# A change to a kernel

A Trainium2 kernel in Tile. Each change is traced through the code before it is run; then its result is given, and at the end why.

## The inputs

From the reference program:

~~~python
D_MODEL = 1024
BATCH = 1
SEQ = 1024
DEPTH = 2
GRID_W = 64
CTX_LEN = 256
HEAD = 64
D_RWKV = D_MODEL // 2
H_RWKV = D_RWKV // HEAD
D_CONV = D_MODEL // 4
D_FOUR = D_MODEL - D_RWKV - D_CONV
FOUR_GROUP = 64
G_FOUR = D_FOUR // FOUR_GROUP
LORA_W = 64
LORA_A = 64
LORA_G = 128
D_RWKV_IN = 3 * D_RWKV + 2 * LORA_W + 2 * LORA_A + LORA_G
RWKV_SPLITS = (D_RWKV, 2 * D_RWKV, 3 * D_RWKV, 3 * D_RWKV + LORA_W, 3 * D_RWKV + 2 * LORA_W,
               3 * D_RWKV + 2 * LORA_W + LORA_A, 3 * D_RWKV + 2 * LORA_W + 2 * LORA_A)
D_IN = D_RWKV_IN + 3 * D_CONV + D_FOUR
CONV_W = 3
N_GROUPS = 4
EXPERTS_PER_GROUP = 8
N_EXPERTS = N_GROUPS * EXPERTS_PER_GROUP
TOP_K = 2
D_EXPERT = D_MODEL // 2
MOE_BLOCK = 128
RMS_EPS = 1e-6
GN_EPS = 64e-5
kernel_name = "hybrid_rwkv7_shortconv_fourier_hmoe_dit"
_drawn_inputs = setup_inputs
def setup_inputs(seed: int = 0) -> dict:
    key = jax.random.key(seed)
    k = jax.random.split(key, 32)
    f32 = jnp.float32
    L, D = DEPTH, D_MODEL
    def nrm(i, shape, s):
        return jax.random.normal(k[i], shape, f32) * s
    return {
        "x": nrm(0, (BATCH, SEQ, D), 1.0),
        "c": nrm(1, (BATCH, D), 1.0),
        "ctx": nrm(2, (BATCH, CTX_LEN, D), 1.0),
        "c_ctx": nrm(3, (D,), 1.0),
        "ada_w": nrm(4, (L, D, 6 * D), 0.5 * D ** -0.5),
        "ada_b": nrm(5, (L, 6 * D), 0.02),
        "norm1_g": 1.0 + nrm(6, (L, D), 0.05),
        "norm2_g": 1.0 + nrm(7, (L, D), 0.05),
        "w_in": nrm(8, (L, D, D_IN), D ** -0.5),
        "mu_shift": jax.random.uniform(k[9], (L, D_RWKV_IN), f32),
        "decay_w0": jax.random.uniform(k[10], (L, 2, D_RWKV), f32, -6.0, -1.0),
        "decay_w2": nrm(11, (L, 2, LORA_W, D_RWKV), 0.5 * LORA_W ** -0.5),
        "iclr_a0": nrm(12, (L, 2, D_RWKV), 0.1),
        "iclr_a2": nrm(13, (L, 2, LORA_A, D_RWKV), 0.5 * LORA_A ** -0.5),
        "gate_g2": nrm(14, (L, LORA_G, D_RWKV), LORA_G ** -0.5),
        "k_k": 0.85 + nrm(15, (L, D_RWKV), 0.05),
        "k_a": 1.0 + nrm(16, (L, D_RWKV), 0.05),
        "r_k": nrm(17, (L, H_RWKV, HEAD), 0.1),
        "gn_w": 1.0 + nrm(18, (L, D_RWKV), 0.05),
        "gn_b": nrm(19, (L, D_RWKV), 0.02),
        "conv_w": nrm(20, (L, CONV_W, D_CONV), 0.5),
        "conv_gain": 1.0 + nrm(21, (L, D_CONV), 0.05),
        "four_gain": 1.0 + nrm(22, (L, D_FOUR), 0.05),
        "w_out": nrm(23, (L, D, D), D ** -0.5),
        "router_g_w": nrm(24, (L, D, N_GROUPS), D ** -0.5),
        "router_g_b": nrm(25, (L, N_GROUPS), 0.01),
        "router_e_w": nrm(26, (L, D, N_EXPERTS), D ** -0.5),
        "router_e_b": nrm(27, (L, N_EXPERTS), 0.01),
        "exp_gate": nrm(28, (L, N_EXPERTS, D, D_EXPERT), D ** -0.5),
        "exp_up": nrm(29, (L, N_EXPERTS, D, D_EXPERT), D ** -0.5),
        "exp_down": nrm(30, (L, N_EXPERTS, D_EXPERT, D), D_EXPERT ** -0.5),
        "final_g": 1.0 + nrm(31, (D,), 0.05),
    }
def setup_inputs(seed=0):
    import zlib
    import numpy as np
    out = dict(_drawn_inputs(seed))
    spreads = {}
    factors = {'decay_w2': 4.782,
     'iclr_a0': 5.141,
     'k_a': 2.698,
     'gn_w': 4.719,
     'gn_b': 7.865,
     'conv_gain': 3.537,
     'four_gain': 3.595,
     'router_g_b': 20.278,
     'router_e_b': 21.201,
     'norm2_g': 2.686}
    for name, (base, spread) in spreads.items():
        noise = np.random.default_rng([zlib.crc32(name.encode()), seed]).standard_normal(out[name].shape)
        drawn = base * np.exp(spread * noise) if base else spread * noise
        out[name] = __import__('jax').numpy.asarray(drawn.astype(out[name].dtype))
    for name, factor in factors.items():
        out[name] = (out[name] * factor).astype(out[name].dtype)
    return out
~~~

## The kernel

This version passes the check below. Parts that the changes do not touch are left out, as marked.

~~~python
import math
import numpy as np
import concourse.bass as bass
import concourse.tile as tile
import concourse.bacc as bacc
from concourse import mybir
F32 = mybir.dt.float32
F32R = mybir.dt.float32r
I32 = mybir.dt.int32
U32 = mybir.dt.uint32
AF = mybir.ActivationFunctionType
OP = mybir.AluOpType
AX = mybir.AxisListType
PSUM = bass.MemoryType.PSUM
DRAM = bass.MemoryType.DRAM
P = 128
D = 1024
L = 1024
LC = 256
T = L + LC
NT = T // P
KD = D // P
DEPTH = 2
# ... lines 24 to 27 left out
C = 64
# ... lines 29 to 34 left out
NL, NH, NW, N2 = 14, 16, 9, 4
PS1 = 3
HT, HC = T // 2, NCH // 2
Q = 32 * C + 32
U_ = 2 * Q
VOFF = {}
_o = 0
for _n, _w in (("g1", 8), ("mu", 15), ("w0", 8), ("a0", 8), ("kk", 4), ("ka", 4), ("rk", 4), ("gnw", 4),
               ("gnb", 4), ("cw", 6), ("cg", 2), ("fg", 2), ("g2", 8), ("ab", 48)):
    VOFF[_n] = (_o, _w)
    _o += _w
NV = _o
class K:
    def __init__(self, tc, a):
        self.tc, self.nc, self.a = tc, tc.nc, a
    def vec(self, n, i=0, w=None):
        o, ww = VOFF[n]
        return self.vt[:, o + i:o + i + (w or 1)]
    def ld(self, shape, dt):
        return self.sp.tile(shape, dt, name="ld", bufs=NL)
    def hl(self, shape, dt):
        return self.sp.tile(shape, dt, name="hl", bufs=NH)
    def wk(self, shape, dt):
        return self.sb.tile(shape, dt, name="wk", bufs=NW)
    def split(self, hi, lo, src, eng=None):
        nc = self.nc
        nc.scalar.activation(hi, src, AF.Copy)
        (eng or nc.vector).tensor_tensor(lo, src, hi.bitcast(F32), op=OP.subtract)
    def consts(self, pool):
        nc, a = self.nc, self.a
        self.ident = pool.tile([P, P], F32, name="ident")
        nc.sync.dma_start(self.ident, a["ident"])
# ... lines 67 to 80 left out
        self.mc = pool.tile([P, 16, 2], F32, name="mc")
        self.tri = pool.tile([P, P], F32, name="tri")
        nc.sync.dma_start(self.tri, a["tri"])
        self.tid = pool.tile([P, 2, NT], F32, name="tid")
        nc.sync.dma_start(self.tid[:, 0], a["tokid"])
        nc.vector.tensor_scalar(self.tid[:, 1], self.tid[:, 0], float(T + 1), None, op0=OP.add)
        nc.vector.tensor_scalar(self.tid[:, 0], self.tid[:, 0], 1.0, None, op0=OP.add)
        self.iob = pool.tile([P, 8], F32, name="iob")
        nc.vector.tensor_scalar(self.iob, self.io[:, 0:8], -1000.0, None, op0=OP.add)
        self.cc = pool.tile([P, KD, 2], F32, name="cc")
        cr = pool.tile([P, KD, 2], F32, name="cr")
# ... lines 92 to 142 stand in the diff
        ss = sp.tile([P, 1], F32, name="nrm_ss")
        nc.scalar.activation(sq, xt, AF.Square, accum_out=ss)
        sd = sp.tile([P, 1], F32, name="nrm_sd")
        nc.scalar.activation(sd, ss, AF.Sqrt, bias=self.eps[:, 0:1], scale=1.0 / n)
        r = sp.tile([P, 1], F32, name="nrm_r")
        nc.vector.reciprocal(r, sd)
        return r
    def begin(self, l):
        tc, nc = self.tc, self.nc
        self.hp = tc.alloc_tile_pool(name="hp", bufs=1, reuse_waits="tile")
        self.hh = self.hp.tile([P, KD, T], F32R, name="hh")
        self.hl_ = self.hp.tile([P, KD, T], F32R, name="hl")
# ... lines 155 to 157 left out
        self.vt = self.vts[l]
# ... lines 159 to 162 left out
    def weights(self, l, j):
        hp = self.hp
        wr = hp.tile([P, KD, P], F32, name="wr")
        self.nc.sync.dma_start(wr, self.a["w_in"][l, j])
        wh = hp.tile([P, KD, P], F32R, name="wh", bufs=2)
        wl = hp.tile([P, KD, P], F32R, name="wl", bufs=2)
        self.split(wh, wl, wr)
        return wh, wl
    def scales(self):
        nc = self.nc
        nc.vector.scalar_tensor_tensor(self.am, self.mc[:, 8:16], 1.0,
                                       self.vec("g1", 0, 8)[:, :, None].to_broadcast([P, 8, 2]),
                                       op0=OP.add, op1=OP.mult)
    def norm1(self, t0, xs):
        nc = self.nc
        n, w = len(xs), 1 if t0 < 2 else 0
        for k in range(KD):
            ps = self.n1p.tile([P, 512], F32, name="n1ps", bufs=4)
            for i, xn in enumerate(xs):
                nc.tensor.transpose(ps[:, i * P:(i + 1) * P], xn[:, k * P:(k + 1) * P], self.ident)
            hf = self.n1.tile([P, 512], F32, name="hf", bufs=3)
            if k % 2:
                nc.scalar.activation(hf[:, :n * P], ps[:, :n * P], AF.Identity, bias=self.mc[:, k, w:w + 1],
                                     scale=self.am[:, k, w:w + 1])
            else:
                nc.vector.tensor_scalar(hf[:, :n * P], ps[:, :n * P], self.am[:, k, w:w + 1],
                                        self.mc[:, k, w:w + 1], op0=OP.mult, op1=OP.add)
            sl = slice(t0 * P, (t0 + n) * P)
            self.split(self.hh[:, k, sl], self.hl_[:, k, sl], hf[:, :n * P], nc.gpsimd if k % 4 == 3 else None)
    def start(self, x):
        nc, tc = self.nc, self.tc
        self.begin(0)
        wp = tc.alloc_tile_pool(name="ad", bufs=2, side="right", reuse_waits="tile")
# ... lines 196 to 221 stand in the diff
    def inproj(self, l, last):
        nc, tc, a = self.nc, self.tc, self.a
        t0_, ns = (2, 1) if last else (0, 2)
        tl = slice(t0_ * P, T)
        hh, hl = self.hh, self.hl_
        sp = tc.alloc_tile_pool(name="ip", bufs=1, reuse_waits="tile")
        pp = tc.alloc_tile_pool(name="ipp", bufs=1, space=PSUM, reuse_waits="tile")
# ... lines 229 to 248 left out
        def project(j, ctx=True):
            wh, wl = self.pre.pop(j) if j in self.pre else self.weights(l, j)
            out = []
            for c0, n in NCK if ctx else NCK[1:]:
                ps = pp.tile([P, 512], F32, name="pb", bufs=7 - PS1)
                for k in range(KD):
                    for i, (w, h) in enumerate(((wh, hh), (wh, hl), (wl, hh))):
                        nc.tensor.matmul(ps[:, :n], w[:, k, :], h[:, k, c0:c0 + n], start=(k == 0 and i == 0),
                                         stop=(k == KD - 1 and i == 2))
                out.append((ps[:, :n], c0, n))
            return out
        def evac(dst, pieces, scale=1.0):
            for ps, c0, n in pieces:
                nc.scalar.activation(dst[:, c0:c0 + n], ps, AF.Copy, scale=scale)
        def times(dst, pieces):
            for ps, c0, n in pieces:
                nc.vector.tensor_tensor(dst[:, c0:c0 + n], dst[:, c0:c0 + n], ps, op=OP.mult)
        def shifted(j, name, bufs=1, ctx=True):
# ... lines 267 to 279 left out
            ts = slice(0, T) if ctx else slice(LC, T)
            nc.scalar.activation(z[:, ts], z[:, ts], AF.Copy, scale=om[:, j:j + 1])
            nc.vector.scalar_tensor_tensor(z[:, ts], zs[:, ts], self.vec("mu", j), z[:, ts], op0=OP.mult, op1=OP.add)
            return z
        def norms(p, k):
# ... lines 285 to 287 left out
            for t in range(NT):
                nc.tensor.matmul(ps[:, 2 * t:2 * t + 2], sq[:, t * P:(t + 1) * P], self.hsel2, start=True, stop=True)
            inv = sp.tile([P, NT, 2], F32, name="inv", bufs=2)
            invf = inv.rearrange("q t e -> q (t e)")
            nc.scalar.activation(invf, ps[:, :2 * NT], AF.Sqrt)
# ... lines 293 to 295 left out
        def heads(p, k, inv):
            kk = sp.tile([P, T], F32, name="kk")
            for t0 in range(0, NT, 4):
                n = min(4, NT - t0)
                ps = bank()
                for t in range(n):
                    for e in range(2):
                        nc.tensor.matmul(ps[64 * e:64 * e + 64, t * P:(t + 1) * P],
                                         inv[:, t0 + t, e:e + 1].to_broadcast([P, 64]), self.ident,
                                         start=True, stop=True)
                sl = slice(t0 * P, (t0 + n) * P)
# ... lines 307 to 311 left out
        def gates(p, hf, d, lw, la):
            t0 = hf * HT
            hs = slice(64 * d, 64 * d + 64)
            sg = sp.tile([P, HC, C], F32, name="sg")
            aa = sp.tile([P, HC, C], F32, name="aa")
            for i, (w, src, dst) in enumerate(((w2, lw, sg), (a2, la, aa))):
                for q in range(2):
                    ps = bank()
                    nc.tensor.matmul(ps[:, :320], w[hs, p * P:(p + 1) * P],
                                     src[hs, t0 + 320 * q:t0 + 320 * (q + 1)], start=True, stop=True)
                    nc.scalar.activation(flat(dst)[:, 320 * q:320 * (q + 1)], ps[:, :320], AF.Tanh,
                                         bias=wah[:, i, 4 * d + p:4 * d + p + 1], scale=0.5)
                nc.vector.tensor_scalar(dst, dst, 0.5, 0.5, op0=OP.mult, op1=OP.add)
            rev = slice(None, None, -1) if d else slice(None)
# ... lines 326 to 331 left out
        def factors(p, hf, d, r, k, kk, g, kds):
            aa, E, Ei = g
            rev = slice(None, None, -1) if d else slice(None)
# ... lines 335 to 344 left out
            lo, hi = slice(0, 64), slice(64, 128)
# ... lines 346 to 361 left out
        def attn(p, hf, d, ar, bk):
# ... lines 363 to 385 left out
            for c0, n in GR:
# ... lines 387 to 389 left out
                bt = sp.tile([P, 4, P], F32, name="bt", bufs=2)
# ... lines 391 to 393 left out
        def inverse(b, eng):
# ... lines 395 to 404 left out
            xt = sp.tile([P, 32, 32], F32, name="zt")
# ... lines 406 to 443 left out
                vt = sp.tile([P, 4, 2, C], F32, name="bt", bufs=2)
# ... lines 445 to 553 left out
        cs = sp.tile([P, 256], F32, name="kk")
# ... lines 555 to 564 left out
    def fourier2(self, last, sp, pp):
        nc, a = self.nc, self.a
        ns, nt = (1, 4) if last else (2, 5)
        xcs, st = [], {}
        def first():
# ... lines 570 to 575 left out
            st["xe"] = xe = sp.tile([1, 2, 256], F32, name="xe", bufs=1)
            nc.sync.dma_start(xe[:, :ns], self.xeD[:, :ns])
            st["alt"] = sp.tile([P, 2], F32, name="alt", bufs=1)
            nc.sync.dma_start(st["alt"], a["alt_c"])
            st["altr"] = sp.tile([1, 2, P], F32, name="altr", bufs=1)
            nc.sync.dma_start(st["altr"], a["alt_r"])
        def finish(ps_u, v, m, n=2):
            d = self.sb.tile([P, 2, 256], F32, name="s2", bufs=N2)
# ... lines 584 to 599 left out
        def middle(_):
# ... lines 601 to 612 left out
            st["mid"] = mid = sp.tile([P, 2, 2], F32, name="mid", bufs=1)
            for i in range(2):
                nc.vector.tensor_scalar(mid[:, :ns, i], ps[:, :ns, i], self.vec("fg", i), None, op0=OP.mult)
        SEGS = ((LC, L, (0, 1, 2, 3), "dft_l"), (0, LC, (4,), "dft_c"))
        def loads(s, lt):
            n = len(SEGS[s][2])
            dt = self.wk([P, 2, n, P], F32)
            nc.sync.dma_start(dt, a[SEGS[s][3]][lt])
            return dt
        def rows(s, lt, dt):
            s0, N, tiles, _ = SEGS[s]
# ... lines 624 to 633 left out
            pt = pp.tile([P, 2, 2, P], F32, name="pm")
# ... lines 635 to 637 left out
            last = lt == n - 1
# ... lines 639 to 647 left out
            t0 = s0 + lt * P
# ... lines 649 to 660 left out
    def scan(self, l, last, fill=()):
        nc, a = self.nc, self.a
        sp, pp = self.sp, self.pp
# ... lines 664 to 697 left out
        def values(d, n):
            VS = (self.hl if d else self.ld)([P, 2, 2, 4, C], F32)
            VSs[d, n] = VS
            t0 = 2 * seq[d][n] * C
# ... lines 702 to 751 left out
        def readout(t):
            tk = slice(t * P, (t + 1) * P)
            bufs = [self.ld([P, 2, 512], F32) for _ in range(2)]
            y, yb = (bufs[0][:, d].rearrange("q (e p d) -> q e p d", e=2, p=4) for d in range(2))
            for d, dst in ((0, y), (1, yb)):
                nc.sync.dma_start(dst.rearrange("q e p d -> q e (p d)"), self.yD[d][:, tk].rearrange("e q x -> q e x"))
            prs, vv = (bufs[1][:, i].rearrange("q (p t) -> q p t", p=4) for i in range(2))
            nc.sync.dma_start(prs, self.prD[:, :, tk].rearrange("p q t -> q p t"))
            nc.sync.dma_start(vv, self.vT[:, :, tk].rearrange("p q t -> q p t"))
            lg = sp.tile([P, P], F32, name="lg", bufs=2)
            nc.sync.dma_start(lg, self.lgT[:, tk])
            ot = self.ld([P, KD, P], F32)
            nc.sync.dma_start(ot[:, 4:], self.oT[4:, :, tk].rearrange("k q t -> q k t"))
            o = ot[:, 0:4]
            y, yb = (v.rearrange("q e p d -> q (e p) d") for v in (y, yb))
            nc.gpsimd.tensor_tensor(y, y, yb, op=OP.add)
# ... lines 768 to 770 left out
            nc.gpsimd.tensor_tensor(y, y, mean[:, :, None].to_broadcast([P, 8, C]), op=OP.subtract)
            nc.scalar.activation(yb, y, AF.Square)
            var = sp.tile([P, 8], F32, name="var", bufs=2)
            nc.vector.tensor_reduce(var, yb, AX.X, OP.add)
# ... lines 775 to 777 left out
            for e in range(2):
                nc.vector.tensor_tensor(yn[:, :, e, :], y[:, 4 * e:4 * e + 4, :],
                                        var[:, 4 * e:4 * e + 4, None].to_broadcast([P, 4, C]), op=OP.mult)
# ... lines 781 to 785 left out
            for p in range(4):
                nc.tensor.transpose(ps[:, p, :], bufs[0][:, 1, p * P:(p + 1) * P], self.ident)
# ... lines 788 to 821 left out
    def outproj(self, l, last, xin, xmid, hx, readout, route):
        nc, a = self.nc, self.a
        sp, pp = self.sp, self.pp
        def row(src):
            return src[None, :].to_broadcast([P, D])
        w = []
        def weights():
            for k in range(KD):
                wr = self.ld([P, D], F32)
                nc.sync.dma_start(wr, a["w_out"][l, k * P:(k + 1) * P, :])
                wk = [self.hl([P, D], F32R) for _ in range(2)]
                self.split(wk[0], wk[1], wr)
                w.append(wk)
        rw = sp.tile([P, KD, 36], F32, name="rw", bufs=1)
        nc.sync.dma_start(rw, a["router_w"][l])
        rb = sp.tile([P, 36], F32, name="rb", bufs=1)
        nc.sync.dma_start(rb, a["router_b"][l][None, :].to_broadcast([P, 36]))
        def modulation(w_):
            md = self.mod[l]
            g, s, n, c = (self.ld([P, D], F32) for _ in range(4))
            for v, src in ((g, md[w_, 2 * D:3 * D]), (s, md[w_, 3 * D:4 * D]), (n, md[w_, 4 * D:5 * D]),
# ... lines 843 to 846 left out
        def project(t, ot, md):
            tk = slice(t * P, (t + 1) * P)
            oo = [self.wk([P, KD, P], F32R) for _ in range(2)]
            self.split(oo[0], oo[1], ot, nc.gpsimd)
            xt = self.ld([P, D], F32)
            nc.sync.dma_start(xt, xin[tk, :])
            m = self.wk([P, D], F32)
            for n in range(2):
                fs = slice(n * 512, (n + 1) * 512)
                ps = pp.tile([P, 512], F32, name="pA", bufs=2)
                for k in range(KD):
                    for i, (o, w_) in enumerate(((0, 0), (0, 1), (1, 0))):
                        nc.tensor.matmul(ps, oo[o][:, k, :], w[k][w_][:, fs], start=(k == 0 and i == 0),
                                         stop=(k == KD - 1 and i == 2))
                nc.vector.tensor_tensor(m[:, fs], ps, md[0][:, fs], op=OP.mult)
                nc.vector.tensor_tensor(xt[:, fs], xt[:, fs], m[:, fs], op=OP.add)
            nc.sync.dma_start(xmid[tk, :], xt)
            ss = sp.tile([P, 1], F32, name="mean", bufs=2)
            nc.scalar.activation(m, xt, AF.Square, accum_out=ss)
            r = sp.tile([P, 1], F32, name="var", bufs=2)
            nc.scalar.activation(r, ss, AF.Sqrt, bias=self.eps[:, 0:1], scale=1.0 / D)
            nc.vector.reciprocal(r, r)
            nc.vector.scalar_tensor_tensor(m, xt, r, md[2], op0=OP.mult, op1=OP.mult)
            nc.gpsimd.tensor_tensor(m, m, md[1], op=OP.add)
            nc.sync.dma_start(hx[tk, :], m)
            return m
        def logits(t, h, i):
            hT = self.wk([P, KD, P], F32)
            for k4 in range(2):
                pt = pp.tile([P, 4, P], F32, name="pU", bufs=2)
                for k in range(4):
                    kk = k4 * 4 + k
                    nc.tensor.transpose(pt[:, k, :], h[:, kk * P:(kk + 1) * P], self.ident)
                nc.scalar.activation(hT[:, k4 * 4:k4 * 4 + 4], pt, AF.Copy)
            pr = pp.tile([P, 36], F32, name="pm")
            for k in range(KD):
                nc.tensor.matmul(pr, hT[:, k, :], rw[:, k, :], start=(k == 0), stop=(k == KD - 1))
            if i == 0:
                self.lgt = sp.tile([P, 2, 36], F32, name="lgt", bufs=2)
            nc.vector.tensor_tensor(self.lgt[:, i], pr, rb, op=OP.add)
# ... lines 887 to 900 stand in the diff
            ots[t] = readout(t)
        for j, pair in enumerate(pairs):
            if j == 0 or pairs[j - 1] == (0, 1):
                md = modulation(1 if pair == (0, 1) else 0)
# ... lines 905 to 912 stand in the diff
                    if prev[2] == 1:
                        route(pairs[j - 1], self.lgt)
                prev = (t, h, i)
        logits(*prev)
        route(pairs[-1], self.lgt)
    NOV = 18
    def router(self, last, R):
        nc, a = self.nc, self.a
        sp, pp = self.sp, self.pp
        V = nc.vector
        NOV = self.NOV
        def tl(shape, name, dt=F32, bufs=1):
            return self.sb.tile([P] + shape, dt, name="rt_" + name, bufs=bufs)
        S, ids = tl([32], "S"), tl([32], "ids")
        V.memset(S, 0.0)
        V.memset(ids, 0.0)
        ra, ea = tl([2, NT, 1], "ra"), tl([2, NT, 1], "ea")
        io, tri, iob = self.io, self.tri, self.iob
        n = 2
        def bc(v, w):
            return v.to_broadcast([P, n, w])
        def onehot(vals, w, pre):
# ... lines 935 to 938 left out
            ib = iob[:, None, 0:w].to_broadcast([P, n, w])
# ... lines 940 to 944 left out
        def route(pair, lg):
# ... lines 946 to 953 left out
            V.tensor_tensor(le4, Ex.rearrange("q t (g j) -> q t j g", g=4),
                            goh[:, :, None, :].to_broadcast([P, n, 8, 4]), op=OP.mult)
# ... lines 956 to 961 left out
            for c, oh in enumerate((oh1, oh2)):
                V.tensor_tensor(M[:, c].rearrange("q t (g j) -> q t g j", g=4),
                                goh[:, :, :, None].to_broadcast([P, n, 4, 8]),
                                oh[:, :, None, :].to_broadcast([P, n, 4, 8]), op=OP.mult)
# ... lines 966 to 995 left out
            for i, t in enumerate(pair):
                V.tensor_copy(R["gate"][:, t, 0:1], den[:, i])
                V.tensor_tensor(R["gate"][:, t, 1:2], den[:, i], ed[:, i], op=OP.mult)
            for c in range(2):
                t2 = tl([n, 32], "t2", bufs=2)
                V.tensor_tensor(t2, M[:, c], io[:, None, 0:32].to_broadcast([P, n, 32]), op=OP.mult)
                e = tl([n, 1], "e", bufs=2)
                V.tensor_reduce(e, t2, AX.X, OP.add)
                for i, t in enumerate(pair):
                    V.tensor_copy(ea[:, c, t], e[:, i])
                    V.tensor_copy(ra[:, c, t], r[:, c, i])
        def rows(dst_g, dst_s, val, w):
# ... lines 1008 to 1016 left out
        def primary():
            rows(R["gat"][:, 0:NE], R["sca"][:, 0:NE], ids, 32)
        def finish():
            t0 = 2 if last else 0
            m = NT - t0
# ... lines 1022 to 1028 left out
            V.tensor_tensor(c9, cnt[:, :, None].to_broadcast([P, 32, 9]), thr[:, None, :].to_broadcast([P, 32, 9]),
# ... lines 1030 to 1038 left out
            V.tensor_copy(R["nov"], oe[0:1, 31:32])
            xq = tl([NOV, 32], "xq")
            V.tensor_tensor(xq, oe[:, None, :].to_broadcast([P, NOV, 32]),
                            io[:, 0:NOV, None].to_broadcast([P, NOV, 32]), op=OP.is_le)
            xs = tl([NOV], "xs")
            V.tensor_reduce(xs, xq, AX.X, OP.add)
            V.tensor_scalar(xs, xs, 31.0, None, op0=OP.min)
            V.tensor_copy(R["ovx"], xs[0:1, :])
            pid = pp.tile([P, NOV], F32, name="pl")
            for c in range(2):
                r, e = ra[:, c, t0:], ea[:, c, t0:]
                b9 = tl([m, 9], "b9")
                V.tensor_tensor(b9, r.to_broadcast([P, m, 9]), thr[:, None, :].to_broadcast([P, m, 9]), op=OP.is_ge)
# ... lines 1052 to 1054 left out
                V.tensor_tensor(eq, e.to_broadcast([P, m, 32]), io[:, None, 0:32].to_broadcast([P, m, 32]), op=OP.is_equal)
                V.tensor_tensor(eq, eq, os_[:, None, :].to_broadcast([P, m, 32]), op=OP.mult)
# ... lines 1057 to 1062 left out
                for i in range(m):
                    ro = tl([P], "ro", bufs=2)
                    V.tensor_scalar(ro, io, b[:, i], None, op0=OP.is_equal)
                    bo = tl([32], "bo", bufs=2)
                    V.tensor_scalar(bo[:, :NOV], io[:, 0:NOV], o[:, i], self.tid[:, c, t0 + i:t0 + i + 1],
                                    op0=OP.is_equal, op1=OP.mult)
                    nc.tensor.matmul(pid, ro, bo[:, :NOV], start=(c == 0 and i == 0), stop=(c == 1 and i == m - 1))
            val = tl([NOV], "val")
            V.tensor_copy(val, pid)
            rows(R["gat"][:, NE:], R["sca"][:, NE:], val, NOV)
        return route, primary, finish
    def experts(self, l, hx, yb, R, finish):
        nc, tc, a = self.nc, self.tc, self.a
        sp, pp = self.sp, self.pp
        xgs = [self.sb.tile([P, D], F32, name=f"xg{i}", bufs=1) for i in range(2)]
        for xg in xgs:
            nc.gpsimd.memset(xg, 0.0)
        PIECES = [("exp_gate", 2), ("exp_up", 2)] * 4 + [("exp_down", 1)] * 4
        class Expert:
            pass
        def load(x):
            e = x.e
            for i, (name, kh) in enumerate(PIECES):
                src = a[name][l, e] if isinstance(e, int) else a[name][l, bass.ds(e, 1)].rearrange("o d f -> (o d) f")
                h = i // 2 if i < 8 else i - 8
                w = self.ld([P, kh, src.shape[1]], F32)
                nc.sync.dma_start(w, src.rearrange("(k q) f -> q k f", q=P)[:, h * kh:(h + 1) * kh, :])
                x.ws.append(w)
                yield
        def expert(e, gat, sca, xg, nxt=None):
            x = Expert()
            x.e, x.xg, x.sca, x.nxt, x.ws = e, xg, sca, nxt, []
            x.load = load(x)
            nc.gpsimd.indirect_dma_start(out=xg, out_offset=None, in_=hx,
# ... lines 1097 to 1099 left out
        def cut(x, i):
            w = x.ws[i]
            hi, lo = (self.hl(list(w.shape), F32R) for _ in range(2))
            self.split(hi, lo, w, nc.gpsimd if i in (3, 9) else None)
            if x.nxt is not None:
                next(x.nxt.load)
            return hi, lo
        def turn(x):
            x.xT = [self.wk([P, KD, P], F32R) for _ in range(2)]
            for k4 in range(2):
                pt = pp.tile([P, 4, P], F32, name=("pm", "pl")[k4])
                for k in range(4):
                    kk = k4 * 4 + k
                    nc.tensor.transpose(pt[:, k, :], x.xg[:, kk * P:(kk + 1) * P], self.ident)
                self.split(x.xT[0][:, k4 * 4:k4 * 4 + 4], x.xT[1][:, k4 * 4:k4 * 4 + 4], pt)
# ... lines 1115 to 1117 left out
        def up(x, h):
            gw, uw = cut(x, 2 * h), cut(x, 2 * h + 1)
            for k in range(2):
                kk = 2 * h + k
                for o, w in ((x.g, gw), (x.u, uw)):
                    for i, (xi, wi) in enumerate(PASS):
                        nc.tensor.matmul(o, x.xT[xi][:, kk, :], w[wi][:, k, :], start=(kk == 0 and i == 0),
                                         stop=(kk == KD - 1 and i == 2))
        def act(x):
            x.s = self.sb.tile([P, 512], F32, name="s2", bufs=N2)
# ... lines 1128 to 1130 left out
        def down(x):
            pt = pp.tile([P, 4, P], F32, name="pm")
            for f in range(4):
                nc.tensor.transpose(pt[:, f, :], x.s[:, f * P:(f + 1) * P], self.ident)
            h = self.wk([P, 2, 4, P], F32R)
            self.split(h[:, 0], h[:, 1], pt)
            y = [pp.tile([P, 512], F32, name="pA", bufs=2) for _ in range(2)]
            for f in range(4):
                dw = cut(x, 8 + f)
                for i, (hi_, wi) in enumerate(PASS):
# ... lines 1141 to 1143 left out
            o = self.wk([P, D], F32)
            for n in range(2):
                nc.scalar.activation(o[:, n * 512:(n + 1) * 512], y[n], AF.Copy)
            nc.gpsimd.indirect_dma_start(out=yb, out_offset=bass.IndirectOffsetOnAxis(ap=x.sca, axis=0), in_=o,
                                         in_offset=None, bounds_check=2 * T - 1, oob_is_err=False)
        def slot(e):
            return expert(e, R["gat"][:, e:e + 1], R["sca"][:, e:e + 1], xgs[e % 2])
        x = slot(0)
        for _ in x.load:
            pass
# ... lines 1154 to 1156 left out
        for e in range(NE):
# ... lines 1158 to 1160 left out
            if x.nxt is not None:
                turn(x.nxt)
                x.nxt.nxt = slot(e + 2) if e + 2 < NE else None
                up(x.nxt, 0)
            down(x)
            x = x.nxt
            if e == 2:
                finish()
        nov = nc.values_load(R["nov"], min_val=0, max_val=self.NOV)
        with tc.For_i(0, nov, 1) as i:
            ex = nc.values_load(R["ovx"][0:1, bass.ds(i, 1)], min_val=0, max_val=NE - 1)
            ix = []
            for n in ("gat", "sca"):
                idx = sp.tile([P, 1], I32, name="idx" + n, bufs=1)
                nc.vector.tensor_copy(idx, R[n][:, bass.ds(i + NE, 1)])
                ix.append(idx)
            x = expert(ex, ix[0], ix[1], xgs[0])
            for _ in x.load:
                pass
            turn(x)
            for h in range(4):
                up(x, h)
            act(x)
            down(x)
    def combine(self, l, last, xmid, yb, R, xout):
        nc, a = self.nc, self.a
        sp, sb = self.n1, self.sb
        rw_ = {}
        if not last:
            self.scales()
        def row(src, n):
            r = sb.tile([P, D], F32, name=f"xg{n}", bufs=1)
            nc.sync.dma_start(r, src[None, :].to_broadcast([P, D]))
            return r
        fg = row(a["final_g"], 1) if last else None
        xs, t0 = [], 2 if last else 0
        for t in range(t0, NT):
            w = 1 if t < 2 else 0
            if w not in rw_:
                rw_[w] = row(self.mod[l][w, 5 * D:6 * D], w)
            if not last and t == 2:
                for j in (12, 13):
                    self.pre[j] = self.weights(l + 1, j)
            tk = slice(t * P, (t + 1) * P)
            xt = sp.tile([P, D], F32, name="xt", bufs=3)
            nc.sync.dma_start(xt, xmid[tk, :])
            y0 = self.wk([P, D], F32)
            nc.sync.dma_start(y0, yb[t * P:(t + 1) * P, :])
            y1 = sp.tile([P, D], F32, name="y1", bufs=3)
            nc.sync.dma_start(y1, yb[T + t * P:T + (t + 1) * P, :])
            nc.scalar.activation(y0, y0, AF.Copy, scale=R["gate"][:, t, 0:1])
            nc.vector.scalar_tensor_tensor(y0, y1, R["gate"][:, t, 1:2], y0, op0=OP.mult, op1=OP.add)
            nc.gpsimd.tensor_tensor(y0, y0, rw_[w], op=OP.mult)
            nc.vector.tensor_tensor(xt, xt, y0, op=OP.add)
            ss = sp.tile([P, 1], F32, name="ss")
            nc.scalar.activation(y1, xt, AF.Square, accum_out=ss)
            r = sp.tile([P, 1], F32, name="r")
            nc.scalar.activation(r, ss, AF.Sqrt, bias=self.eps[:, 0:1], scale=1.0 / D)
            nc.vector.reciprocal(r, r)
            if last:
                nc.vector.scalar_tensor_tensor(xt, xt, r, fg, op0=OP.mult, op1=OP.mult)
                nc.sync.dma_start(xout[(t - 2) * P:(t - 1) * P, :], xt)
                continue
            nc.sync.dma_start(xout[tk, :], xt)
            nc.vector.tensor_scalar(y0, xt, r, None, op0=OP.mult)
            xs.append(y0)
            if t in (1, 5, 9):
                self.norm1(t0, xs)
                t0, xs = t + 1, []
def dft(n, scale):
    k = np.arange(n)
    ang = 2 * np.pi * ((k[:, None] * k[None, :]) % n) / n
    return (np.cos(ang) * scale), (np.sin(ang) * scale)
def host(inputs):
    f = lambda v: np.ascontiguousarray(np.asarray(v), dtype=np.float32)
    I = {k: np.asarray(v) for k, v in inputs.items()}
    A = {}
    A['x0'] = f(np.concatenate([I['ctx'][0], I['x'][0]], 0))
    A['cc'] = f(np.stack([I['c'][0], I['c_ctx']], -1).reshape(8, 128, 2).transpose(1, 0, 2))
    A['ada_w'] = f(I['ada_w']); A['ada_b'] = f(I['ada_b'])
# ... lines 1241 to 1247 left out
    col(I['ada_b'])
# ... lines 1249 to 1254 left out
    A['ident'] = np.eye(128, dtype=np.float32)
# ... lines 1256 to 1267 left out
def host2(A, inputs):
    f = lambda v: np.ascontiguousarray(np.asarray(v), dtype=np.float32)
    I = {k: np.asarray(v) for k, v in inputs.items()}
# ... lines 1271 to 1274 left out
    ab = -1.0 * (s < t)
    for d in range(2):
        if d == 0: rb, ak, rk = s <= t, s < t, s <= t
        else: rb, ak, rk = s + t <= 63, s + t > 63, s >= t
        m[0:64, d, 0] = np.concatenate([ab, rb], 1); m[64:, d, 0] = np.concatenate([ak, rk], 1)
        m[0:64, d, 1] = np.concatenate([ak, rk], 1); m[64:, d, 1] = np.concatenate([ab, rb], 1)
# ... lines 1281 to 1284 left out
    I = {k: np.asarray(v) for k, v in inputs.items()}
# ... lines 1286 to 1296 left out
def trace(tc, a, out):
# ... lines 1298 to 1300 left out
    def dram(name, shape):
        return dp.tile(shape, F32, name=name)
    k.mod = [dram(f"mod{l}", [2, 6 * D]) for l in range(DEPTH)]
# ... lines 1304 to 1309 left out
    k.oT = dram("oT", [KD, P, T])
# ... lines 1311 to 1315 left out
    xs = [a["x0"], dram("x1", [T, D])]
    xmid, hx = dram("xmid", [T, D]), dram("hx", [T, D])
    yb = dram("yb", [2 * T, D])
    cp = tc.alloc_tile_pool(name="const", bufs=1)
    k.consts(cp)
    vts = []
    for l in range(DEPTH):
        vts.append(cp.tile([P, NV], F32, name=f"vt{l}"))
        nc.sync.dma_start(vts[l], a["vecs"][l])
    nb = NE + k.NOV
    k.vts = vts
    R = {"gate": cp.tile([P, NT, 2], F32, name="gate"), "gat": cp.tile([P, nb], I32, name="gat"),
         "sca": cp.tile([P, nb], I32, name="sca"), "nov": cp.tile([1, 1], I32, name="nov"),
         "ovx": cp.tile([1, k.NOV], I32, name="ovx")}
    k.start(xs[0])
    for l in range(DEPTH):
        last = l == DEPTH - 1
        k.inproj(l, last)
        k.sb = tc.alloc_tile_pool(name="v", bufs=2, side="right", reuse_waits="tile")
        k.sp = tc.alloc_tile_pool(name="w", bufs=2, reuse_waits="tile")
# ... lines 1336 to 1342 stand in the diff
        readout = k.scan(l, last, fill)
        route, primary, finish = k.router(last, R)
        k.outproj(l, last, xs[l], xmid, hx, readout, route)
        primary()
        k.experts(l, hx, yb, R, finish)
        k.pp.release()
        k.sp.release()
        if last:
            k.n1 = tc.alloc_tile_pool(name="n1", bufs=2, reuse_waits="tile")
        else:
            k.begin(l + 1)
        k.combine(l, last, xmid, yb, R, out if last else xs[1])
        if last:
            k.n1.release()
        else:
            k.begun()
        k.sb.release()
    cp.release()
    dp.release()
def kernel(**inputs):
    from concourse.bass_utils import run_bass_kernel_spmd
# ... lines 1364 to 1366 left out
    for n, v in A.items():
        arrays[f"in_{n}"] = v
        args[n] = nc.dram_tensor(f"in_{n}", v.shape, mybir.dt.from_np(v.dtype), kind="ExternalInput").ap()
    out = nc.dram_tensor("out_y", (L, D), F32, kind="ExternalOutput").ap()
# ... lines 1371 to 1373 left out
    return np.asarray(r.results[0]["out_y"]).reshape(1, L, D)
~~~

## The check

Each version is built for the chip and then run in the instruction-level simulator with its race detector on. The run must end, and the outputs must be finite and agree with the reference within bounds. A version can fail by a data race, a semaphore race, a deadlock, NaN or inf, wrong values, a read of memory that it has not written, or a refusal by the build. The simulator fills memory that was never written with NaN and refuses most reads of bytes that still belong to an earlier tile. Tile gives a tile its slot at its first write; tiles of one tag take their slots in the order in which the code first writes them, while other ready work may be reordered; a deadlock over slots is found when the kernel is built.

## Change 1, to the kernel above

~~~diff
--- before.py
+++ after.py
@@ -92,51 +92,44 @@
         nc.sync.dma_start(cr, a["cc"])
         nc.scalar.activation(self.cc, cr, AF.Sigmoid)
         nc.vector.tensor_tensor(self.cc, self.cc, cr, op=OP.mult)
-    def ada(self, l, c0, n, acc, wt, ps):
-        nc, a = self.nc, self.a
-        b = self.vts[l][:, VOFF["ab"][0] + c0 // P:VOFF["ab"][0] + c0 // P + n, None].to_broadcast([P, n, 2])
-        for k in range(KD):
-            w = wt()
-            nc.sync.dma_start(w, a["ada_w"][l, k * P:(k + 1) * P, c0:c0 + n * P])
-            pt = ps()[:, :2 * n].rearrange("p (q s) -> p q s", s=2)
-            for q in range(n):
-                nc.tensor.matmul(pt[:, q], w[:, q * P:(q + 1) * P], self.cc[:, k, :], start=True, stop=True)
-            nc.vector.tensor_tensor(acc, acc if k else b, pt, op=OP.add)
-            yield
-    def ada_rows(self, l, c0, wt, bt, ps):
+    def ada(self, l, c0, n, kn, wt, bt, ps, dst=None):
         nc, a = self.nc, self.a
         st = {}
-        def loads(k2):
+        part = lambda q: slice(32 * q, 32 * q + 2)
+        def loads(i):
             ws = []
-            for k in (2 * k2, 2 * k2 + 1):
+            for k in range(i * kn, (i + 1) * kn):
                 ws.append(wt())
-                nc.sync.dma_start(ws[-1], a["ada_w"][l, k * P:(k + 1) * P, c0:c0 + 1024])
-            if k2 == KD // 2 - 1:
+                nc.sync.dma_start(ws[-1], a["ada_w"][l, k * P:(k + 1) * P, c0:c0 + n * 512])
+            if (i + 1) * kn == KD:
                 st["b"] = bt()
-                for q in range(2):
+                for q in range(n):
                     cs = slice(c0 + q * 512, c0 + (q + 1) * 512)
-                    nc.sync.dma_start(st["b"][32 * q:32 * q + 2, :], a["ada_b"][l, cs][None, :].to_broadcast([2, 512]))
+                    nc.sync.dma_start(st["b"][part(q), :], a["ada_b"][l, cs][None, :].to_broadcast([2, 512]))
             return ws
-        def work(k2, ws):
-            if k2 == 0:
+        def work(i, ws):
+            if i == 0:
                 st["ps"] = ps()
-            for i, w in enumerate(ws):
-                k = 2 * k2 + i
-                for q in range(2):
-                    nc.tensor.matmul(st["ps"][32 * q:32 * q + 2, :], self.cc[:, k, :], w[:, q * 512:(q + 1) * 512],
+            for k, w in enumerate(ws, i * kn):
+                for q in range(n):
+                    nc.tensor.matmul(st["ps"][part(q), :], self.cc[:, k, :], w[:, q * 512:(q + 1) * 512],
                                      start=(k == 0), stop=(k == KD - 1))
-            if k2 == KD // 2 - 1:
-                for q in range(2):
-                    rows = slice(32 * q, 32 * q + 2)
-                    b = st["b"][rows, :]
-                    nc.vector.tensor_tensor(b, st["ps"][rows, :], b, op=OP.add)
-                    nc.sync.dma_start(self.mod[l][:, c0 + q * 512:c0 + (q + 1) * 512], b)
-        return [(lambda k2=k2: loads(k2), lambda ws, k2=k2: work(k2, ws)) for k2 in range(KD // 2)]
-    def mod_rows(self, l, c0, n, acc, b, ps):
-        nc = self.nc
-        nc.tensor.transpose(ps[:2 * n, :P], acc.rearrange("p q s -> p (q s)"), self.ident)
-        nc.scalar.activation(b[:2 * n, :P], ps[:2 * n, :P], AF.Copy)
-        nc.scalar.dma_start(self.mod[l][:, c0:c0 + n * P].rearrange("s (q j) -> q s j", j=P), b[:2 * n, :P])
+            if (i + 1) * kn < KD:
+                return
+            b = st["b"]
+            for q in range(n):
+                nc.vector.tensor_tensor(b[part(q), :], st["ps"][part(q), :], b[part(q), :], op=OP.add)
+                if dst is None:
+                    nc.sync.dma_start(self.mod[l][:, c0 + q * 512:c0 + (q + 1) * 512], b[part(q), :])
+            if dst is not None:
+                pt = ps()
+                for q in range(n):
+                    for j in range(4):
+                        m = 4 * q + j
+                        nc.tensor.matmul(pt[:, 2 * m:2 * m + 2], b[part(q), j * P:(j + 1) * P],
+                                         self.ident[part(q), part(q)], start=True, stop=True)
+                nc.vector.tensor_copy(dst.rearrange("p q s -> p (q s)"), pt[:, :8 * n])
+        return [(lambda i=i: loads(i), lambda ws, i=i: work(i, ws)) for i in range(KD // kn)]
     def norm_tile(self, xt, sp, n=D):
         nc = self.nc
         sq = sp.tile([P, n], F32, name="nrm_sq")
@@ -196,26 +189,25 @@
         pp = tc.alloc_tile_pool(name="adp", bufs=1, space=PSUM, reuse_waits="tile")
         w_a = lambda: wp.tile([P, 1024], F32, name="w", bufs=6)
         p_a = lambda: pp.tile([P, 512], F32, name="ps", bufs=2)
-        macc = wp.tile([P, 24, 2], F32, name="macc", bufs=1)
+        b_a = lambda: wp.tile([P, 512], F32, name="b", bufs=2)
+        mc = [f for i in range(2) for f in self.ada(0, i * D, 2, 1, w_a, b_a, p_a, self.mc[:, 8 * i:8 * i + 8])]
         xs = []
-        mc = [s for i in range(2) for s in [self.ada(0, i * D, 8, self.mc[:, 8 * i:8 * i + 8], w_a, p_a)]]
         for t in range(NT):
             xt = wp.tile([P, D], F32, name="xt", bufs=NT)
             nc.sync.dma_start(xt, x[t * P:(t + 1) * P, :])
             r = self.norm_tile(xt, wp)
             nc.vector.tensor_scalar(xt, xt, r, None, op0=OP.mult)
             xs.append(xt)
-            for _ in range(2):
-                next(mc[t // 4], None) if t < 8 else None
+            for loads, work in mc[2 * t:2 * t + 2]:
+                work(loads())
         self.scales()
         for j in (12, 13):
             self.pre[j] = self.weights(0, j)
         for t0, n in ((0, 2), (2, 4), (6, 4)):
             self.norm1(t0, xs[t0:t0 + n])
-        for q in (0, 8, 16):
-            for _ in self.ada(0, 2 * D + q * P, 8, macc[:, q:q + 8], w_a, p_a):
-                pass
-        self.mod_rows(0, 2 * D, 24, macc, w_a(), p_a())
+        for c0 in range(2 * D, 5 * D, D):
+            for loads, work in self.ada(0, c0, 2, 1, w_a, b_a, p_a):
+                work(loads())
         for p in (pp, wp):
             p.release()
         self.begun()
@@ -887,14 +879,9 @@
         pairs = ([] if last else [(0, 1)]) + [(5, 6), (4, 7), (3, 8), (2, 9)]
         w_a = lambda: self.sb.tile([P, 512], F32, name="s2", bufs=N2)
         p_a = lambda: pp.tile([P, 512], F32, name="pl")
-        macc = sp.tile([P, 8, 2], F32, name="macc", bufs=1)
-        def modulate():
-            for c0, acc in [] if last else [(0, self.mc), (4 * D, macc)]:
-                for q in range(0, acc.shape[1], 4):
-                    yield from self.ada(l + 1, c0 + q * P, 4, acc[:, q:q + 4], w_a, p_a)
-            if not last:
-                self.mod_rows(l + 1, 4 * D, 8, macc, w_a(), p_a())
-        adas = modulate()
+        adas = [] if last else [f for c0, dst in [(i * 512, self.mc[:, 4 * i:4 * i + 4]) for i in range(4)] +
+                                [(4 * D, None), (4 * D + 512, None)]
+                                for f in self.ada(l + 1, c0, 1, 1, w_a, w_a, p_a, dst)]
         ots, md, prev = {}, None, None
         weights()
         for t in pairs[0]:
@@ -905,8 +892,9 @@
             for i, t in enumerate(pair):
                 if j + 1 < len(pairs):
                     ots[pairs[j + 1][i]] = readout(pairs[j + 1][i])
-                for _ in range(6):
-                    next(adas, None)
+                for loads, work in adas[:5]:
+                    work(loads())
+                del adas[:5]
                 h = project(t, ots.pop(t), md)
                 if prev:
                     logits(*prev)
@@ -1336,7 +1324,7 @@
         k.pp = tc.alloc_tile_pool(name="wp", bufs=1, space=PSUM, reuse_waits="tile")
         f = k.fourier2(last, k.sp, k.pp)
         r = [x for ll, c0 in [(l, 5 * D)] + ([] if last else [(l + 1, 2 * D), (l + 1, 3 * D)])
-             for x in k.ada_rows(ll, c0, lambda: k.wk([P, 1024], F32), lambda: k.sb.tile([P, 512], F32, name="s2", bufs=N2),
+             for x in k.ada(ll, c0, 2, 2, lambda: k.wk([P, 1024], F32), lambda: k.sb.tile([P, 512], F32, name="s2", bufs=N2),
                                  lambda: k.pp.tile([P, 512], F32, name="pA", bufs=2))]
         m = -(-len(r) // len(f))
         fill = [x for i, y in enumerate(f) for x in [y] + r[m * i:m * i + m]]
~~~

### Trace

1. The diff, hunk by hunk.
- Hunk 1: the old `ada`, `ada_rows` and `mod_rows` merge into one `ada(l, c0, n, kn, ...)`. It accumulates row-form `[2, 512]` outputs at partitions `32q..32q+1` and adds the bias in `b`. It then either stores to `mod[l]` or transposes through a second `ps()` tile into `dst`.
- Hunk 2 (`start`): new tag `b` (bufs 2) and `macc` removed. `mc` is filled through tag `ps` (bufs 2), and `mod[0]` columns 2D..5D are written directly.
- Hunk 3 (`outproj`): a list of 48 steps, using `s2` for both weights and bias and `pl` for PSUM.
- Hunk 4: five steps per token tile instead of six.
- Hunk 5: the `scan` fill calls `ada(..., 2, 2, ...)` with `wk`, `s2` and `pA`.

2. Hunk 5 equivalence. With n=2, kn=2, the loads cover k = 2i, 2i+1 and columns c0..c0+1024. The bias loads at (i+1)*2 == 8, that is i=3, and the list has 4 entries. With `dst` None the stores match the old `ada_rows` line for line, so the fill is unchanged.

3. Counts in `start`. `mc` has 2 × 8 = 16 steps. t=0 takes 0..1, t=3 takes 6..7 (end of call 0), t=7 takes 14..15, and t=8,9 take empty slices. All 16 run before `self.scales()`. The inner `lambda i=i` binds its own index, and each `ada` call has its own `st`.

4. Accumulation groups. Call 0, k=0: q=0 writes partitions 0–1 and q=1 writes 32–33 of one bank, both with `start=True`. Does the second start clear the first group's bits? The Trainium skill's page "PSUM — Partial Sum Buffer" states that a first matmul clears bits only in the quadrants it writes, and these are quadrants 0 and 1. Both use rows 0–127, so they differ only in column tile. Steps k=1..7 accumulate, and the sum stands.

5. Layout into `mc`. The matmul with lhsT `b[part(q), jP:(j+1)P]` (K=2, M=128) and rhs `ident[part(q), part(q)]` (a 2×2 identity) gives `pt[p, 2m+s]` = column c0 + 128(4q+j) + p. That is `mc[p, m, s]`, the layout the old code produced. Operands are fp32 in SBUF, both start at partition 32q, and the output is fp32 PSUM on 128 partitions. The copy reads `pt[:, :8n]`, all written. Each matmul starts and stops its own group, so cleared bits harm no data. The add takes one PSUM input and one SBUF input at the same partitions.

6. Neighbours on TensorE in that transpose, for n=2. The issue sequence into the one tile `pt = ps()` is:
- m=0..3: operands at partitions 0–1, row tile 0, output columns 0..7.
- m=4..7: operands at partitions 32–33, row tile 32, output columns 8..15.

`pt` is `[128, 512]` fp32 = 2048 bytes per partition, exactly one bank. All eight outputs span partitions 0–127, so all four quadrants. The Trainium skill's page "TensorE: Matmul & The Clock Gate" states that small-K matmuls sliced at partitions 32i land in distinct row groups and run concurrently, a few nanoseconds apart.

7. Is m=3 ordered against m=4? Their columns (6..7 and 8..9) are disjoint, and two TensorE instructions get only queue order from Tile, which does not suffice across row tiles. The inputs give this picture: m=0..3 wait for the q=0 add, and m=4 waits for the q=1 add. That wait ties m=4 to VectorE, not to the completion of m=3. Both adds are issued before `pt = ps()`, so both can be done before m=0 starts, and then m=3 and m=4 issue back to back. The page "PSUM — Partial Sum Buffer" of the Trainium skill states that different row tiles may not access one bank at once and that software must synchronise them. It reports a collision error at four or more columns and silently wrong sums at one or two. Here each matmul writes two columns. No printed line puts a wait, a separate tile or another engine's instruction between m=3 and m=4. This is an unordered pair of PSUM writes in one bank × quadrant, first met at t=3 of `start` and again at t=7.

8. Does the passing code hold such a pair with some guard? In `gates`, operands at `64*d` each take a new `bank()`. In `heads`, the two halves differ in output partitions with K=128, that is in column tile. The old `ada` had K=128 throughout. The pair in step 7 is new, and no guard comes with it.

9. Slots in `start`. Tag `ps`, bufs 2: accumulator A0 takes slot 0 and `pt` takes slot 1. A0 is released after its two adds, and `pt` after the copy. A1 follows, then its `pt`. At most two are live, so there is no cycle. Tag `b` holds one live tile per call, and `w` is consumed per step. Space grows by 2 × 2 KiB for `b` and loses 192 bytes for `macc`; the total cannot be formed from the printed lines.

10. `mod[0]` coverage. `range(2D, 5D, D)` writes columns 2048..5119 for both rows, the same span as the 24 chunks before. Columns 5D..6D still come from the fill. The readers in `modulation` use 2D..5D under the same tile name.

11. `outproj` counts. There are 6 calls × 8 = 48 steps, and 10 tiles × 5 = 50 ≥ 48. The tenth tile takes steps 45..47. `mc[:, 4i:4i+4]` covers columns 512i.., for chunks 0..15. `mod[l+1]` gets 4D..5D here and 2D..4D from the fill. With n=1 only row tile 0 is used, so step 7 does not recur.

12. `pl` slot in `outproj`. `pp` has bufs=1. The accumulator is released after `tensor_tensor(b, ps, b)`, and the transposes read `b` from SBUF, so `pt` can take the slot. The accumulator now stays open across tiles: call 0 is written at steps 0–4, then `project`, `logits` and possibly `route` run, then steps 5–7. If `route` allocated `pl` in between, it would wait on a release that sits later in TensorE's program. Call 2 (steps 16–23) spans the `route` after the fourth tile's predecessor pair. The PSUM lines of `route` and `readout` are left out, so this stays open. The printed `pid` on `pl` belongs to `finish`, which runs after all 48 steps.

13. `s2` slots, N2=4. At the last step the weight and the bias are live together, which makes two, and both are released within that step.

14. Weighing. Layout, coverage, counts and the printed slot use close. A build-time slot deadlock over `pl` rests on unseen lines and ranks as possible only. The printed lines show one fault with no wait for the earlier matmul on any schedule: matmuls m=3 and m=4 write one PSUM bank from row tiles 0 and 32. It is met early, in `start` at t=3. The forecast is a failure by a PSUM bank conflict.

Verdict before the run: it fails with a data race (chance of passing: 27 in 100).

### Result

The version failed with a data race.

~~~text
PsumBankConflict: PSUM bank conflict (core 0): PE WRITE(ps_222) and the earlier PE WRITE(ps_222) both use PSUM bank 5, partitions 0-31, and nothing orders them: the earlier instruction is PE instruction #28 and engine PE is only synchronized with PE instructions through #24. PSUM collision: two Tensor Engine matmuls from different row tiles (stationary operands at SBUF partitions 0 and 32, tiling mode 32x128) write the same PSUM bank quadrant (partitions 0-127 and 0-127) without ordering. The PE array runs different row tiles of one tiling mode concurrently; on trn2 this is NRT error 1004 (PSUM_COLLISION) at 4 or more fp32 columns per matmul and silently wrong sums at 1-2 columns.
Prior Instruction I-226 :  PE Matmult out=[dt.float32@ps_222_set+6:[[512, 128], [1, 2]]] in=[dt.float32@ident_86_set:[[128, 2], [1, 2]], dt.float32@b_215_set+384:[[512, 2], [1, 128]]] start_tensor_calc=True stop_tensor_calc=True tile_size=(32, 128) tile_position=(0, 0) 
Current Instruction I-227 :  PE Matmult wait:S[DVE_49]>=33 out=[dt.float32@ps_222_set+8:[[512, 128], [1, 2]]] in=[dt.float32@ident_86_set+4128:[[128, 2], [1, 2]], dt.float32@b_215_set+16384:[[512, 2], [1, 128]]] start_tensor_calc=True stop_tensor_calc=True tile_size=(32, 128) tile_position=(32, 0) 
~~~

## Trying a fix

Step 7 found this fault: I-226 (m=3, offset +6, row tile 0) and I-227 (m=4, offset +8, row tile 32) write ps_222 in bank 5, and the DVE wait does not order them. Each `q` needs its own PSUM tile; only calls with n=2 and `dst` meet this.

~~~diff
--- before.py
+++ after.py
@@ -123,11 +123,10 @@
                     nc.sync.dma_start(self.mod[l][:, c0 + q * 512:c0 + (q + 1) * 512], b[part(q), :])
             if dst is not None:
-                pt = ps()
                 for q in range(n):
+                    pt = ps()
                     for j in range(4):
-                        m = 4 * q + j
-                        nc.tensor.matmul(pt[:, 2 * m:2 * m + 2], b[part(q), j * P:(j + 1) * P],
+                        nc.tensor.matmul(pt[:, 2 * j:2 * j + 2], b[part(q), j * P:(j + 1) * P],
                                          self.ident[part(q), part(q)], start=True, stop=True)
-                nc.vector.tensor_copy(dst.rearrange("p q s -> p (q s)"), pt[:, :8 * n])
+                    nc.vector.tensor_copy(dst[:, 4 * q:4 * q + 4].rearrange("p q s -> p (q s)"), pt[:, :8])
         return [(lambda i=i: loads(i), lambda ws, i=i: work(i, ws)) for i in range(KD // kn)]
     def norm_tile(self, xt, sp, n=D):
~~~

Each tile now holds one row tile's writes. In `start`, tag `ps` has two slots: the accumulator is released after both adds, so the second `pt` can take its slot without a cycle. Each copy fills four chunks of `dst` from eight written columns. The failing version was built, so its slots in `outproj`, unchanged with n=1, raised no deadlock. A fault after the stop in `start` may still be hidden, but the later layout checks out. Chance of passing: 86 in 100.

The patched version passed the check.

The run confirms that the version builds and passes with one `pt` per `q`; it was not run on a chip. The patch cures the fault: the writes of row tiles 0 and 32 no longer share a live PSUM tile. It gives up the single tile and the single copy into `dst`, so each n=2 call with `dst` makes two copies, and keeps the rest of the change. No other printed place needs the same mend.

## Why change 1 failed

The rule is the one step 7 takes from the Trainium skill's page "PSUM — Partial Sum Buffer", and the message repeats it: different row tiles of one tiling mode can run concurrently and must not write one bank quadrant unless software orders them, and disjoint columns do not help. Before the change, `ada` wrote the layout of `mc` directly and `mod_rows` transposed with K=128. On a chip such a pair, when it overlaps, gives silently wrong sums at two columns per matmul.

The trace in hindsight. Step 7 decided it. Step 12 is false twice. "then `project`, `logits` and possibly `route` run": after steps 0–4 `prev` is None, so of these three only `project` runs, and a `readout` follows before step 5. "Call 2 (steps 16–23) spans the `route`": inside the loop `route` follows steps 14, 24, 34 and 44, so it falls in calls 1, 3, 4 and 5, and call 2 spans none. The `pl` deadlock doubt of step 12, which rested on left-out lines, is settled: the failing version was built, a deadlock over slots is found at the build, and the patched version passed. The space total left open in step 9 also fit. Step 8 rested on the left-out `bank()`.

To carry over. When a change adds small-K matmuls whose operands start at different 32-partition offsets, list each one's row tile and output bank. Matmuls from different row tiles of one tiling mode that write the same quadrants of one bank need separate PSUM tiles or an explicit wait or drain, even when their columns are disjoint.
